# A change to a kernel

A Trainium2 kernel in raw Bass. Each change is traced through the code before it is run; then its result is given, and at the end why.

## The inputs

From the reference program:

~~~python
D_MODEL = 1024
BATCH = 1
SEQ = 512
DEPTH = 1
GDN_HEADS = 4
GDN_DK = 64
GDN_DV = 64
GDN_CONV = 4
GDN_CHUNK = 64
MOBA_HEADS = 4
MOBA_HD = 64
MOBA_BLOCK = 256
MOBA_TOPK = 3
MOBA_QCHUNK = 32
MLA_HEADS = 4
MLA_Q_LORA = 192
MLA_KV_LORA = 128
MLA_NOPE = 64
MLA_ROPE = 32
MLA_V = 64
MLA_QBLOCK = 128
ROPE_THETA = 10000.0
S5_GROUP = 16
S5_GROUPS = 16
S5_WIDTH = S5_GROUP * S5_GROUPS
S5_STATE = 64
D_FF = 2816
FFN_CONV = 3
EPS = 1e-6
GDN_W = GDN_HEADS * GDN_DV
MOBA_W = MOBA_HEADS * MOBA_HD
MLA_W = MLA_HEADS * MLA_V
D_MIX = GDN_W + MOBA_W + MLA_W + S5_WIDTH
SPLITS = (GDN_HEADS * GDN_DK, GDN_HEADS * GDN_DK, GDN_W, GDN_W, GDN_HEADS, GDN_HEADS,
          MOBA_W, MOBA_W, MOBA_W,
          MLA_Q_LORA, MLA_KV_LORA, MLA_ROPE,
          S5_WIDTH)
N_IN = sum(SPLITS)
kernel_name = 'hymba_style_hybrid_trunk'
~~~

The reference program's inputs, by name, type and shape:

~~~text
x: float32 [1, 512, 1024]
norm1_g: float32 [1, 1024]
w_in: float32 [1, 1024, 2408]
gdn_conv_w: float32 [1, 4, 768]
gdn_a_log: float32 [1, 4]
gdn_dt_bias: float32 [1, 4]
gdn_norm_g: float32 [1, 64]
mla_q_norm_g: float32 [1, 192]
mla_w_uq: float32 [1, 192, 384]
mla_kv_norm_g: float32 [1, 128]
mla_w_ukv: float32 [1, 128, 512]
s5_lam_re: float32 [1, 16, 64]
s5_lam_im: float32 [1, 16, 64]
s5_b_re: float32 [1, 16, 64, 16]
s5_b_im: float32 [1, 16, 64, 16]
s5_c_re: float32 [1, 16, 16, 64]
s5_c_im: float32 [1, 16, 16, 64]
s5_d: float32 [1, 16, 16]
s5_log_dt: float32 [1, 16]
s5_glu_w: float32 [1, 256, 256]
s5_glu_b: float32 [1, 256]
w_out: float32 [1, 1024, 1024]
norm2_g: float32 [1, 1024]
ffn_w_up: float32 [1, 1024, 5632]
ffn_conv_w: float32 [1, 3, 5632]
ffn_w_down: float32 [1, 2816, 1024]
final_norm_g: float32 [1024]
~~~

## The kernel

This version passes the check below. Parts that the changes do not touch are left out, as marked.

~~~python
import math
from contextlib import ExitStack
import numpy as np
import concourse.bass as bass
from concourse import mybir
F32 = mybir.dt.float32
F32R = mybir.dt.float32r
BF16 = mybir.dt.bfloat16
ALU = mybir.AluOpType
ACT = mybir.ActivationFunctionType
AX = mybir.AxisListType
P = 128
L = 512
TT = L // P
D = 1024
KD = D // P
H = 4
HD = 64
PAIRS = H // 2
CH = 64
NCH = L // CH
QLORA, KVLORA, ROPE, MLA_QK = 192, 128, 32, 96
G, GW, NS = 16, 16, 64
ST = G * NS // P
HALF = L // 2
DFF = 2816
JF = DFF // P
EPS = 1e-6
BIG = 1e30
ROUND = 1.5 * 2.0 ** 23
TWO_PI = (6.28125, 1.9350051879882812e-3, 3.0199159819567529e-7)
A_Q, A_K, A_V, A_Z, A_A, A_B, M_Q, M_K, M_V, C_Q, C_KV, C_KR, S_U = (
    0, 256, 512, 768, 1024, 1028, 1032, 1288, 1544, 1800, 1992, 2120, 2152)
PROJ = [
# ... lines 35 to 43 left out
LEVELS = 6
UNITS = 2 * H * TT
PN = {name: n for n, (name, _) in enumerate(PROJ)}
NPROJ = len(PROJ)
N_OUT0 = NPROJ
N_UP0 = N_OUT0 + KD
N_DOWN0 = N_UP0 + 2 * JF
RING = 4
RAW = 2
V_N1, V_N2, V_CONV, V_QN, V_KVN, V_GLUB, V_SD, V_GN, V_LRE, V_LIM, V_LDT, V_DTB, V_ALOG, V_ROWS = (
    0, 8, 16, 40, 42, 43, 45, 47, 48, 56, 64, 72, 73, 74)
_CONSTS = [("ident", 128), ("istack", 64), ("blockones", 128), ("ones", 128), ("dmask", 64),
# ... lines 56 to 61 left out
CONST_COLS = _at
def constants():
    c = np.zeros((P, CONST_COLS), np.float32)
    def put(name, a):
        c[:a.shape[0], CO[name]:CO[name] + a.shape[1]] = a
# ... lines 67 to 88 left out
    put("ropec", np.tile(np.concatenate([cos, cos]), (4, 1)))
    put("ropes", np.tile(np.concatenate([-sin, sin]), (4, 1)))
# ... lines 91 to 95 left out
def hybrid_trunk(nc, a):
    ctx = ExitStack()
    with ctx:
        def sb(name, shape, dt=F32):
            return ctx.enter_context(nc.sbuf_tensor(name, shape, dt))
        def sem(name):
            return ctx.enter_context(nc.semaphore(name))
# ... lines 103 to 118 left out
        FREE = nc.sbuf_bytes_remaining // 4 - 64
# ... lines 120 to 122 left out
        def take(name, n, at=None):
            start = top[0] if at is None else at
            if at is None:
                top[0] += n
            assert start + n <= FREE, (name, start + n, FREE)
            spans[name] = (start, n)
            return arena[:, start:start + n]
# ... lines 130 to 136 left out
        BD = {n: take("bd" + n, 2 * L).rearrange("p (c a i) -> p c a i", c=NCH, a=2) for n in bd_names}
        cp_names = ["DT", "X", "M1", "VP"]
        CP = {n: take("cp" + n, L).rearrange("p (c i) -> p c i", c=NCH) for n in cp_names}
# ... lines 140 to 147 left out
        work = [take(f"work{n}", L).rearrange("p (h t) -> p h t", h=2) for n in range(8)]
# ... lines 149 to 170 left out
        def works(n, m):
            at = spans[f"work{n}"][0]
            return arena[:, at:at + m * L]
# ... lines 174 to 185 left out
        ps = ctx.enter_context(nc.psum_tensor("ps", [P, 8 * L], F32))
        def bank(b, n=L):
            return ps[:, b * L:b * L + n]
# ... lines 189 to 201 left out
        w_used = sem("w_used")
# ... lines 203 to 274 left out
        unrot_prod = sem("s5_unrotated_products")
        xs_ready = sem("s5_states_ready")
# ... lines 277 to 304 left out
        up_tap = sem("up_first_tap")
        up_conv = sem("up_conv_done")
        up_silu = sem("up_silu_done")
        g_ready = sem("g_ready")
        g_h = sem("g_high_ready")
        g_l = sem("g_low_ready")
        down_done = sem("down_done")
# ... lines 312 to 314 left out
        def C(name, w=None, lo=0, hi=P, off=0):
            w = w or dict(_CONSTS)[name]
            return const[lo:hi, CO[name] + off:CO[name] + off + w]
# ... lines 318 to 325 left out
        def wk(t, slot, w=P):
            return t[:, slot, :].rearrange("p (k n) -> p k n", k=KD)[:, :, 0:w]
        def flat4(t):
            return t.rearrange("p c i -> p (c i)")[0:4, :]
# ... lines 330 to 334 left out
        z_ready = sem("z_silu_ready")
        gout_done = sem("gdn_output_ready")
        vp_ready = sem("beta_v_ready")
        s5mix_h = sem("s5_mix_high")
        attmix_h = sem("attention_mix_high")
        gmix_h = sem("gdn_mix_high")
        s5mix_l = sem("s5_mix_low")
        attmix_l = sem("attention_mix_low")
        gmix_l = sem("gdn_mix_low")
        y_ready_inv = sem("inverse_transposed_ready")
        out_done = sem("out_product_token_tile_done")
        down_done = sem("down_product_token_tile_done")
        mv_t = sem("moba_v_transposed")
        mv_ready = sem("moba_v_ready")
        HT_BANKS = [4, 5, 2, 3, 4, 5, 2, 3]
        YT = ps[0:64, 2 * L:4 * L].rearrange("p (c n) -> p c n", c=NCH)
        rA, rB, rC, rD = flat4(CP["X"]), flat4(CP["M1"]), moq[1][0:4, :], moq[0][0:4, :]
        def slot(n):
            return n % RING
        def arrived(n):
            extra = 16 * (len(PROJ[PN["misc"]][1]) - 1) if n % RAW == PN["misc"] % RAW and n >= PN["misc"] else 0
            return w_loaded[n % RAW], 16 * (n // RAW + 1) + extra
        EXTRA = [16 * (len(PROJ[PN["misc"]][1]) - 1) if r == PN["misc"] % RAW else 0 for r in range(RAW)]
        CONV_TILES = [PN[f"{t}{p}"] for p in range(PAIRS) for t in "qkv"]
        VALUE_TILES = [PN[f"mv{p}"] for p in range(PAIRS)]
# ... lines 360 to 365 left out
        copied = dict(freed_by)
        for p, n in enumerate(VALUE_TILES):
            freed_by[n] = (mv_ready, p + 1)
        mvT = gv[0]
        def blocks(t, c):
            return t[:, c].rearrange("p a i -> p (a i)")
        def flat(t):
            return t.rearrange("p c i -> p (c i)")
        def inverse_steps(p):
            levels = [(step, (p, l)) for l in range(1, LEVELS) for step in ("m1", "m2")]
            return [("m1", (p, 0))] + levels + [("yt", p), ("guw", p)]
        def recurrence(p):
            return [("grec", (p, c)) for c in range(NCH)] + [("gout", p), ("gouT", p)]
        def woven(chain, fill):
            out, done = [], 0
            for m, step in enumerate(chain):
                part = fill[len(fill) * m // len(chain):len(fill) * (m + 1) // len(chain)]
                if part:
                    out += part[0][0]
                out.append(step)
                for n, (before, after) in enumerate(part):
                    out += (before if n else []) + after
            return out
        def proj(*names):
            return [("proj", PN[n]) for n in names]
        ORDER = proj("q0", "k0") + [("table", 0)] + proj("v0") + [("silu", 0), ("gsq", 0)] + proj("misc")
# ... lines 392 to 408 left out
        MLA_BANKS = [5, 6, 7, 0, 1, 5, 6, 7]
        def head_of(u):
            return u // 16, (u // 4) % 4, u % 4
        SCALE = (HD ** -0.5, MLA_QK ** -0.5)
        MIX_BANK = 0
        def transposed_bank(u):
            return (7, 1)[u % 2]
# ... lines 416 to 418 left out
        VROW_DMAS = 14
# ... lines 420 to 422 left out
        def _(sp):
# ... lines 424 to 426 left out
            def load(n, r, dst, src):
                if n is not None and not (isinstance(n, int) and n < RAW):
                    sp.wait_ge(w_l, n - RAW + 1)
                sp.dma_start(dst, src).then_inc(w_loaded[r], 16)
            def load_proj(n):
                r = n % RAW
                for m, (at, col, width) in enumerate(PROJ[n][1]):
                    load(n if m == 0 else None, r, wk(w_raw, r)[:, :, at:at + width],
                         w_in_v[:, :, col:col + width])
            def load_out(k):
                load(N_OUT0 + k, (N_OUT0 + k) % RAW, w_raw[:, (N_OUT0 + k) % RAW, :], w_out_v[k])
            def load_up(i, b, e):
                load(N_UP0 + 4 * i + 2 * b + e, e, wk(w_raw, e),
                     w_up_v[:, :, bass.ds((2 * i + b) * P + e * DFF, P)])
            def load_down(k, r):
                load(N_DOWN0 + k, r, w_raw[:, r, :], w_dn_v[k])
# ... lines 443 to 448 left out
            for k in range(4):
                load_out(k)
            sp.wait_ge(xs_ready, 2 * ST)
            uq_v = a["mla_w_uq"][0].rearrange("r (h n) -> r h n", h=H)
            for k, r0, r1 in ((0, 0, P), (1, P, QLORA)):
# ... lines 454 to 466 left out
            for b in range(2):
                for e in range(2):
                    load_up(0, b, e)
            sp.wait_ge(w_used, N_UP0)
            sp.dma_start(fing, a["final_norm_g"].rearrange("(a n) -> a n", a=1).broadcast_to([P, D])).then_inc(s_fing, 16)
            with sp.Fori(1, JF // 2) as i:
# ... lines 473 to 484 left out
        def rotated_sum(pool, s):
            pool.wait_ge(rot_prod, s + 1)
            if s:
                pool.wait_ge(y_ps, s)
            pool.tensor_tensor(work[4], work[0], work[1], ALU.add).then_inc(rot_sum, 1)
            pool.tensor_tensor(work[5], work[2], work[3], ALU.subtract).then_inc(rot_sum, 1)
        @block.gpsimd
        def _(pool):
# ... lines 493 to 505 left out
            def low(n, r, s):
                pool.wait_ge(w_h, n + 1)
                pool.tensor_tensor(w_lo[:, s, :], w_raw[:, r, :], w_hi[:, s, :].bitcast(F32),
                                   ALU.subtract).then_inc(w_l, 1)
            def low_at(n):
                low(n, n % RAW, slot(n))
            pool.wait_ge(cleared, 4)
            pool.wait_ge(s_ldt, 16)
            pool.tensor_scalar(vrows[V_LDT:V_LDT + 8, :].rearrange("s (g n) -> s g n", g=2),
                               ldt[V_LDT:V_LDT + 8, :].unsqueeze(2).broadcast_to([ST, 2, NS]), 1.0, 0.0,
                               ALU.mult, ALU.add).then_inc(ldt_rows, 1)
            pool.wait_ge(ldt_rows, 1)
            for n in range(3):
                low_at(n)
            nxt = 3
            def v_blocks(p):
                pool.wait_ge(silu_done, 3 * (p + 1))
                if p:
                    pool.wait_ge(uw_ps, p)
                vv = gv[p].rearrange("p (c i) -> p c i", c=NCH)
                pool.wait_ge(bd_cleared, 1)
                for e in range(2):
                    pool.tensor_scalar(BD["Y"][64 * e:64 * e + 64, :, e, :], vv[64 * e:64 * e + 64], 1.0, 0.0,
                                       ALU.mult, ALU.add).then_inc(vbd_ready, 1)
                    pool.wait_ge(vbd_ready, 2 * p + e + 1)
            for step, arg in ORDER:
# ... lines 532 to 535 left out
                elif step == "gsq":
                    p = arg
                    if p:
                        pool.wait_ge(gkk_used, 4 * p)
                        pool.wait_ge(o_ps, NCH * p)
                    for m, (f, t) in enumerate((("DT", gq[p]), ("VP", gk[p]))):
                        pool.wait_ge(silu_done, 3 * p + m + 1)
                        pool.tensor_tensor(flat(CP[f]), t, t, ALU.mult).then_inc(gsq, 1)
                elif step == "gkk":
                    v_blocks(arg)
                elif step == "bu":
                    rotated_sum(pool, arg)
                elif step == "scan":
                    s = arg
                    pool.wait_ge(unrot_prod, s + 1)
                    pool.tensor_tensor(work[4], work[0], work[1], ALU.subtract).then_inc(xs_ready, 1)
                    pool.tensor_tensor(work[5], work[2], work[3], ALU.add).then_inc(xs_ready, 1)
            for n in range(nxt, N_UP0):
                low_at(n)
            with pool.Fori(0, JF // 2) as i:
                for b in range(2):
                    for e in range(2):
                        low(N_UP0 + 4 * i + 2 * b + e, e, 2 * b + e)
            with pool.Fori(0, 5) as i:
                for b in range(4):
                    low(N_DOWN0 + 4 * i + b, b % 2, b)
            for k in range(20, JF):
                low(N_DOWN0 + k, k % 2, k % 4)
        @block.scalar
        def _(act):
            chain = [0]
            def link(ins):
                chain[0] += 1
                ins.then_inc(act_step, 1)
                act.wait_ge(act_step, chain[0])
            act.wait_ge(vclear, 1)
            def row(r0, rows_n, src, c0=0, w=P):
                act.dma_start(vrows[r0:r0 + rows_n, c0:c0 + w], src).then_inc(s_vrows, 16)
# ... lines 574 to 587 left out
            row(V_ALOG, 1, a["gdn_a_log"], w=H)
            def use_ln_exp():
                act.preload_act_table_set("natural_log_exp_and_others")
            use_ln_exp()
# ... lines 592 to 596 left out
            link(act.activation(small[:, 4:8], small[:, 0:4], ACT.Ln, scale=1.0 / D, bias=fixed[:, 0:1]))
            act.activation(small[:, 4:8], small[:, 4:8], ACT.Exp, scale=-0.5).then_inc(xsq, 1)
            def high(n, r, s, where=None):
                sem_, val = where or arrived(n)
                act.wait_ge(sem_, val)
                if not (isinstance(n, int) and n < RING):
                    act.wait_ge(w_used, n - RING + 1)
                act.activation(w_hi[:, s, :], w_raw[:, r, :], ACT.Copy).then_inc(w_h, 1)
            def high_at(n):
                high(n, n % RAW, slot(n))
# ... lines 607 to 617 left out
            S = lambda k: s5p[:, k, :]
            act.activation(S(2), vec[:, V_LDT:V_LDT + 8], ACT.Exp).then_inc(s5_act, 1)
            act.wait_ge(s5_dve, 1)
            act.activation(S(9), S(3), ACT.Exp).then_inc(s5_act, 1)
            act.wait_ge(s5_dve, 2)
            act.activation(S(7), S(6), ACT.Sin).then_inc(s5_act, 1)
            act.activation(S(8), S(16), ACT.Sin).then_inc(s5_act, 1)
            def mix_high(pr):
                act.wait_ge(pv_done, 8 * (pr + 1))
                act.activation(hT_hi[:, 2 + pr, :], bank(MIX_BANK), ACT.Copy).then_inc(attmix_h, 1)
            nxt = 3
            COPY_TO = {"u0": su[0], "u1": su[1], "z0": gz[0], "z1": gz[1], "cq0": cq[0], "cq1": cq[1], "ckv": ckv,
                       "mq0": moq[0], "mq1": moq[1], "mk0": mok[0], "mk1": mok[1], "misc": misc}
            n_conv = 0
            for step, arg in ORDER:
# ... lines 633 to 665 left out
                elif step == "gnorm":
# ... lines 667 to 672 left out
                    act.activation(flat(CP["DT"]), flat(CP["DT"]), ACT.Exp, scale=-0.5,
                                   bias=fixed[:, 1:2]).then_inc(grn, 1)
                    act.activation(flat(CP["VP"]), flat(CP["VP"]), ACT.Exp, scale=-0.5).then_inc(grn, 1)
                elif step == "zsilu":
                    for z in range(PAIRS):
# ... lines 678 to 685 left out
                elif step == "rows" and arg == 0:
# ... lines 687 to 691 left out
                    use_ln_exp()
                    act.activation(small[0:4, 0:1], vec[0:4, V_ALOG:V_ALOG + 1], ACT.Exp).then_inc(row_act, 1)
                    link(act.activation(rB, rB, ACT.Exp, scale=-1.0))
                    act.activation(rB, rB, ACT.Ln, bias=fixed[0:4, 2:3]).then_inc(row_act, 1)
                elif step == "rows":
                    act.wait_ge(row_dve, 2)
                    act.activation(rB, rows[0:4, :], ACT.Exp).then_inc(row_act, 1)
                    act.activation(rows[96:100, :], rD, ACT.Exp).then_inc(row_act, 1)
                elif step == "gates":
                    p = arg
                    act.wait_ge(gbc, 2 * p + 1)
                    act.activation(flat(CP["M1"]), bank(2), ACT.Exp).then_inc(egam, 1)
                    act.activation(glast, bank(2).rearrange("p (c i) -> p c i", c=NCH)[:, :, CH - 1], ACT.Exp).then_inc(egam, 1)
                    act.wait_ge(gnormed, 2 * p + 2)
                    kk = gk[p].rearrange("p (c i) -> p c i", c=NCH)
# ... lines 707 to 711 left out
                    act.wait_ge(dt_arg, p + 1)
                    act.activation(flat(CP["DT"]), flat(CP["DT"]), ACT.Exp).then_inc(dt_ready, 1)
                elif step in ("m1", "yt"):
                    if step == "yt" or arg[1]:
                        act.wait_ge(yt_ps, LEVELS * (arg if step == "yt" else arg[0]) + (LEVELS if step == "yt" else arg[1]))
                        for e in range(2):
                            act.activation(BD["Y"][64 * e:64 * e + 64, :, e, :], YT[:, :, CH * e:CH * e + CH],
                                           ACT.Copy).then_inc(y_ready_inv, 1)
                elif step == "guw":
                    p = arg
                    act.wait_ge(uw_ps, p + 1)
                    act.activation(flat(CP["VP"]), bank(4), ACT.Copy).then_inc(u_ready, 1)
                    act.activation(BD["KN"].rearrange("p c a i -> p (c a i)"), ps[:, 2 * L:4 * L], ACT.Copy).then_inc(wt_ready, 1)
                elif step == "gout":
                    p = arg
                    act.wait_ge(o_ps, NCH * (p + 1))
                    act.activation(flat(CP["M1"]), bank(2), ACT.Square).then_inc(o_sq, 1)
                    act.wait_ge(o_sum, p + 1)
                    link(act.activation(onorm[:, 1], onorm[:, 0], ACT.Ln, scale=1.0 / HD, bias=fixed[:, 0:1]))
                    act.activation(onorm[:, 1], onorm[:, 1], ACT.Exp, scale=-0.5).then_inc(o_fac, 1)
                elif step == "glu" and arg == 0:
                    act.preload_act_table(ACT.Gelu_apprx_tanh)
                    for f in range(2):
                        act.wait_ge(yd_ready, f + 1)
                        act.activation(su[f], su[f], ACT.Gelu_apprx_tanh).then_inc(gelu_ready, 1)
                elif step == "glu":
                    act.preload_act_table(ACT.Sigmoid)
                    for f in range(2):
                        act.wait_ge(glu_ps, f + 1)
                        act.activation(work[f].rearrange("p h t -> p (h t)"), bank(5 + f), ACT.Sigmoid,
                                       bias=vec[:, V_GLUB + f:V_GLUB + f + 1]).then_inc(glu_sig, 1)
                    act.wait_ge(w_used, NPROJ)
                    for f in range(2):
                        act.wait_ge(mix_tmp, f + 1)
                        act.activation(hT_hi[:, 6 + f, :], su[f], ACT.Copy).then_inc(s5mix_h, 1)
                elif step == "gmix":
                    p = arg
                    act.wait_ge(gout_done, p + 1)
                    act.wait_ge(w_used, NPROJ)
                    act.activation(hT_hi[:, p, :], gz[p], ACT.Copy).then_inc(gmix_h, 1)
                elif step == "mla" and arg == 0:
# ... lines 753 to 766 left out
                    link(act.activation(mrs[1], bank(6), ACT.Ln, scale=1.0 / KVLORA, bias=fixed[:, 0:1]))
                    act.activation(mrs[0], mrs[0], ACT.Exp, scale=-0.5).then_inc(mla_rn, 1)
                    act.activation(mrs[1], mrs[1], ACT.Exp, scale=-0.5).then_inc(mla_rn, 1)
                elif step == "mla" and arg == 1:
                    for pair in range(2):
# ... lines 772 to 779 left out
                        act.activation(k96[0:64, 2 * pair, :], bank(b)[0:64], ACT.Copy).then_inc(mla_ev, 1)
                        act.activation(k96[0:64, 2 * pair + 1, :], bank(b)[64:128], ACT.Copy).then_inc(mla_ev, 1)
                    act.wait_ge(krot, 1)
                    for h in range(1, H):
                        act.activation(k96[64:96, h, :], k96[64:96, 0, :], ACT.Copy).then_inc(kcopy, 1)
                    for m in range(2):
                        act.wait_ge(mla_ps, 7 + m)
                        act.activation(mlav[:, 2 * m:2 * m + 2, :].rearrange("p t n -> p (t n)"), bank(MLA_BANKS[6 + m]),
                                       ACT.Copy).then_inc(mla_ev, 1)
                elif step == "att_s":
                    u = arg
                    if u < 0:
                        act.preload_act_table(ACT.Exp)
                        act.wait_ge(w_l, N_OUT0 + RAW + 2)
                    if u + 1 < UNITS:
                        m, h, t = head_of(u + 1)
                        act.wait_ge(sc_max, u + 2)
                        if u >= 1:
                            act.wait_ge(pT_ps, u)
                        act.activation(prob[(u + 1) % 2][:, 0:P * (t + 1)], bank(5 + (u + 1) % 2, P * (t + 1)), ACT.Exp,
                                       bias=smx[:, 1, u + 1:u + 2], scale=SCALE[m],
                                       accum_out=smx[:, 2, u + 1:u + 2]).then_inc(p_exp, 1)
                elif step == "att_t":
                    u = arg
                    if 0 <= u < UNITS:
# ... lines 805 to 814 left out
            def up_split(i, b):
                for e in range(2):
                    n = N_UP0 + 4 * i + 2 * b + e
                    high(n, e, 2 * b + e, (w_loaded[e], 16 * (N_UP0 // 2 + 2 * i + b + 1) + EXTRA[e]))
            up_split(0, 0)
            use_ln_exp()
            def token_norm(t, ready, squared, col):
                act.wait_ge(ready, t + 1)
                act.activation(junk, x_sb[:, t, :], ACT.Square, accum_out=stat[:, col + t:col + t + 1]).then_inc(squared, 1)
                act.wait_ge(squared, 2 * t + 1)
                link(act.activation(stat[:, col + 4 + t:col + 5 + t], stat[:, col + t:col + t + 1], ACT.Ln,
                                    scale=1.0 / D, bias=fixed[:, 0:1]))
                act.activation(stat[:, col + 4 + t:col + 5 + t], stat[:, col + 4 + t:col + 5 + t], ACT.Exp,
                               scale=-0.5).then_inc(squared, 1)
            act.wait_ge(w_used, N_UP0 - 1)
            for t in range(TT):
                token_norm(t, x2_ready, x2_sq, 0)
# ... lines 832 to 834 left out
            def up_evac(i, b):
                j = 2 * i + b
                act.wait_ge(w_used, N_UP0 + 2 * j + 2)
                if not (isinstance(j, int) and j < 2):
                    act.wait_ge(g_ready, j - 1)
                for e in range(2):
                    act.activation(conv[2 * b + e], bank(2 * b + e), ACT.Copy,
                                   scale=taps[:, 2, e * JF + j, :]).then_inc(up_tap, 1)
                act.wait_ge(up_conv, 2 * j + 1)
                act.activation(conv[2 * b], conv[2 * b], ACT.Silu).then_inc(up_silu, 1)
            act.preload_act_table(ACT.Silu)
# ... lines 846 to 848 left out
            up_evac(0, 1)
            up_split(1, 1)
            up_evac(1, 0)
            with act.Fori(2, JF // 2) as i:
                up_split(i, 0)
                up_evac(i - 1, 1)
                up_split(i, 1)
                up_evac(i, 0)
            def g_high(k, s):
                act.activation(hT_hi[:, s, :], g_sb[:, k, :], ACT.Copy).then_inc(g_h, 1)
            for k in range(2):
                high(N_DOWN0 + k, k, k, (w_loaded[k], 16 * (N_DOWN0 // 2 + 1) + EXTRA[k]))
            up_evac(JF // 2 - 1, 1)
            act.wait_ge(w_used, N_DOWN0)
            for k in range(4):
                if k == 0:
                    act.wait_ge(g_ready, JF)
                g_high(k, k)
                if k >= 2:
                    high(N_DOWN0 + k, k % 2, k, (w_loaded[k % 2], 16 * (N_DOWN0 // 2 + k // 2 + 1) + EXTRA[k % 2]))
            with act.Fori(1, 5) as i:
                for b in range(4):
                    act.wait_ge(w_used, N_DOWN0 + 4 * i + b - RING + 1)
                    g_high(4 * i + b, b)
                    high(N_DOWN0 + 4 * i + b, b % 2, b,
                         (w_loaded[b % 2], 16 * (N_DOWN0 // 2 + 2 * i + b // 2 + 1) + EXTRA[b % 2]))
            for k in range(20, JF):
                act.wait_ge(w_used, N_DOWN0 + k - RING + 1)
                g_high(k, k % 4)
                high(N_DOWN0 + k, k % 2, k % 4, (w_loaded[k % 2], 16 * (N_DOWN0 // 2 + k // 2 + 1) + EXTRA[k % 2]))
            use_ln_exp()
            for t in range(TT):
                token_norm(t, x3_ready, x3_sq, 8)
        @block.vector
        def _(dve):
            chain = [0]
            def link(ins):
                chain[0] += 1
                ins.then_inc(dve_step, 1)
                dve.wait_ge(dve_step, chain[0])
            S = lambda k: s5p[:, k, :]
# ... lines 890 to 894 left out
            dve.wait_ge(vec_t, 3)
            dve.tensor_copy(taps[:].rearrange("p t j a -> p (t j a)"), bank(3, 6 * JF)).then_inc(vec_r, 1)
            dve.wait_ge(xsq, 1)
            for t in range(TT):
                dve.tensor_scalar(x_sb[:, t, :], x_sb[:, t, :], small[:, 4 + t:5 + t], None, ALU.mult).then_inc(xn, 1)
            dve.wait_ge(vec_r, 1)
            for k in range(KD):
                dve.wait_ge(hT_h, k + 1)
                dve.scalar_tensor_tensor(hT_lo[:, k, :], bank(HT_BANKS[k]), vec[:, V_N1 + k:V_N1 + k + 1],
                                         hT_hi[:, k, :].bitcast(F32), ALU.mult, ALU.subtract).then_inc(hT_l, 1)
            dve.tensor_scalar(S(0), vec[:, V_LRE:V_LRE + 8], -1e-4, None, ALU.min)
            link(dve.tensor_copy(S(1), vec[:, V_LIM:V_LIM + 8]))
# ... lines 907 to 916 left out
            link(dve.scalar_tensor_tensor(S(16), S(6), -1.0, S(6), ALU.mult, ALU.max))
            dve.tensor_scalar(S(16), S(16), -1.0, math.pi / 2, ALU.mult, ALU.add).then_inc(s5_dve, 1)
            link(dve.tensor_tensor(S(12), S(0), S(0), ALU.mult))
            link(dve.tensor_tensor(S(13), S(1), S(1), ALU.mult))
# ... lines 921 to 964 left out
            def conv_taps(p, j, m, n):
                dst = (gq, gk, gv)[j][p]
                dve.wait_ge(conv0, m + 1)
                for tap, back in ((2, 1), (1, 2), (0, 3)):
                    col = V_CONV + 6 * tap + 2 * j + p
                    ins = dve.scalar_tensor_tensor(dst[:, back:], bank(n % 2)[:, 0:L - back], vec[:, col:col + 1],
                                                   dst[:, back:], ALU.mult, ALU.add)
                    if back < 3:
                        link(ins)
                ins.then_inc(conv_done, 1)
            def y_plus_d(f):
                dve.wait_ge(y_ps, 4 * f + 4)
                dve.scalar_tensor_tensor(su[f], su[f], vec[:, V_SD + f:V_SD + f + 1], bank(7), ALU.mult,
                                         ALU.add).then_inc(yd_ready, 1)
            def mix_low(pr):
                dve.wait_ge(attmix_h, 1 + pr)
                dve.tensor_tensor(hT_lo[:, 2 + pr, :], bank(MIX_BANK), hT_hi[:, 2 + pr, :].bitcast(F32),
                                  ALU.subtract).then_inc(attmix_l, 1)
            def tokc(q, p, e=None):
                v = tok if e is None else tok[64 * e:64 * e + 64]
                return v[:, :, q, p:p + 1].broadcast_to([P if e is None else 64, NCH, CH])
            def half(t, e):
                return t[64 * e:64 * e + 64]
            def ps3(b):
                return bank(b).rearrange("p (c i) -> p c i", c=NCH)
            n_conv = 0
            n_state = 0
            for step, arg in ORDER:
# ... lines 993 to 1008 left out
                elif step == "rows" and arg == 0:
# ... lines 1010 to 1020 left out
                    dve.tensor_tensor(rD.rearrange("p (c i) -> p c i", c=NCH), gam[:, :, CH - 1:CH].broadcast_to([4, NCH, CH]),
                                      gam, ALU.subtract).then_inc(row_dve, 1)
                elif step == "rows":
                    dve.wait_ge(row_act, 5)
                    dve.tensor_tensor(rows[64:68, :], rC, rB, ALU.mult).then_inc(row_dve, 1)
                elif step == "gates":
# ... lines 1027 to 1038 left out
                    dve.scalar_tensor_tensor(CP["DT"], CP["DT"], 0.0, C("dmask").unsqueeze(1).broadcast_to([P, NCH, CH]),
                                             ALU.min, ALU.add).then_inc(dt_arg, 1)
                    for e in range(2):
                        dve.tensor_tensor(half(BD["QD"], e)[:, :, e, :], half(gq[p], e).rearrange("p (c i) -> p c i", c=NCH),
# ... lines 1043 to 1066 left out
                elif step == "m1":
# ... lines 1068 to 1071 left out
                    if l == 0:
                        dve.wait_ge(m1_ready, LEVELS * p + 1)
                        dve.tensor_tensor(CP["X"], istack.unsqueeze(1).broadcast_to([P, NCH, CH]), CP["M1"],
                                          ALU.subtract).then_inc(x_ready, 1)
                elif step == "m2":
                    p, l = arg
                    dve.wait_ge(m2_ps, (LEVELS - 1) * p + l)
                    dve.tensor_tensor(CP["X"], CP["X"], ps3(4), ALU.subtract).then_inc(x_ready, 1)
                elif step == "grec":
                    p, c = arg
                    if c:
                        dve.wait_ge(ws_ps, 7 * p + c)
                        dve.wait_ge(u_ready, p + 1)
                        dve.tensor_tensor(vnew[:, c % 2, :], CP["VP"][:, c, :], bank(4, HD), ALU.subtract).then_inc(vnew_ready, 1)
                    if c < NCH - 1:
                        dve.wait_ge(kv_ps, 7 * p + c + 1)
# ... lines 1088 to 1090 left out
                                dve.wait_ge(o_ps, NCH * p)
                            dve.tensor_copy(state[:, 0, :], kv).then_inc(state_ready, 1)
                        else:
                            dve.wait_ge(o_ps, NCH * p + c)
                            dve.scalar_tensor_tensor(state[:, c % 2, :], state[:, 1 - c % 2, :], glast[:, c:c + 1], kv,
                                                     ALU.mult, ALU.add).then_inc(state_ready, 1)
                        n_state += 1
                        dve.wait_ge(state_ready, n_state)
                elif step == "gout":
                    p = arg
                    dve.wait_ge(o_sq, p + 1)
                    dve.reduce_sum(onorm[:, 0], CP["M1"], axis=AX.X).then_inc(o_sum, 1)
                    dve.wait_ge(o_fac, p + 1)
                    for e in range(2):
                        dve.tensor_tensor(half(BD["QD"], e)[:, :, e, :], half(ps3(2), e),
                                          half(onorm, e)[:, 1, :].unsqueeze(2).broadcast_to([64, NCH, HD]),
                                          ALU.mult).then_inc(o_norm, 1)
                elif step == "gouT":
                    p = arg
                    dve.wait_ge(oT_ps, p + 1)
                    dve.wait_ge(z_ready, p + 1)
                    dve.scalar_tensor_tensor(gz[p], bank(4), vec[:, V_GN:V_GN + 1], gz[p], ALU.mult,
                                             ALU.mult).then_inc(gout_done, 1)
                elif step == "bu":
                    s = arg
                    dve.wait_ge(bu_ps, s + 1)
                    if s:
                        dve.wait_ge(xs_ready, 2 * s)
                    c2 = cosT[:, s:s + 1, :].broadcast_to([P, 2, HALF])
                    s2 = sinT[:, s:s + 1, :].broadcast_to([P, 2, HALF])
# ... lines 1121 to 1124 left out
                    dve.tensor_tensor(work[2], bui, c2, ALU.mult)
                    dve.tensor_tensor(work[3], bur, s2, ALU.mult).then_inc(rot_prod, 1)
                elif step == "scan":
                    s = arg
                    mag = S(9)[:, s:s + 1].broadcast_to([P, HALF])
                    for e in range(2):
                        dve.wait_ge(rot_sum, 2 * s + 1 + e)
                        dve.tensor_tensor_scan(work[6 + e][:, 0, :], mag, work[4 + e][:, 0, :], 0.0, ALU.mult, ALU.add).then_inc(dve_step, 1)
                        chain[0] += 1
                    dve.wait_ge(dve_step, chain[0])
# ... lines 1135 to 1138 left out
                    dve.scalar_tensor_tensor(s5c[:, 2:3], wr, ce, s5c[:, 0:1], ALU.mult, ALU.subtract)
                    link(dve.scalar_tensor_tensor(s5c[:, 3:4], wr, se, s5c[:, 1:2], ALU.mult, ALU.add))
                    for e in range(2):
                        ins = dve.tensor_tensor_scan(work[6 + e][:, 1, :], mag, work[4 + e][:, 1, :], s5c[:, 2 + e:3 + e],
                                                     ALU.mult, ALU.add)
                    link(ins)
                    c2 = cosT[:, s:s + 1, :].broadcast_to([P, 2, HALF])
                    s2 = sinT[:, s:s + 1, :].broadcast_to([P, 2, HALF])
                    dve.tensor_tensor(work[0], work[6], c2, ALU.mult)
                    dve.tensor_tensor(work[1], work[7], s2, ALU.mult)
                    dve.tensor_tensor(work[2], work[6], s2, ALU.mult)
                    dve.tensor_tensor(work[3], work[7], c2, ALU.mult).then_inc(unrot_prod, 1)
                    if s == ST // 2:
                        y_plus_d(0)
                elif step == "glu" and arg == 0:
                    y_plus_d(1)
                elif step == "glu":
                    dve.wait_ge(w_used, NPROJ)
                    dve.wait_ge(glu_ps, 2)
                    for f in range(2):
                        dve.wait_ge(glu_sig, f + 1)
                        dve.tensor_tensor(su[f], su[f], work[f].rearrange("p h t -> p (h t)"), ALU.mult).then_inc(mix_tmp, 1)
                    for f in range(2):
                        dve.wait_ge(mix_tmp, f + 1)
                        dve.wait_ge(s5mix_h, f + 1)
                        dve.tensor_tensor(hT_lo[:, 6 + f, :], su[f], hT_hi[:, 6 + f, :].bitcast(F32), ALU.subtract).then_inc(s5mix_l, 1)
                elif step == "gmix":
                    p = arg
                    dve.wait_ge(gout_done, p + 1)
                    dve.wait_ge(gmix_h, p + 1)
                    dve.tensor_tensor(hT_lo[:, p, :], gz[p], hT_hi[:, p, :].bitcast(F32), ALU.subtract).then_inc(gmix_l, 1)
                elif step == "mla" and arg == 0:
                    for m, (t, g, f) in enumerate(((cq[0], V_QN, mrs[0]), (cq[1][0:64], V_QN + 1, mrs[0][0:64]), (ckv, V_KVN, mrs[1]))):
                        dve.wait_ge(mla_rn, 1 if m < 2 else 2)
                        n_ = t.shape[0]
                        dve.scalar_tensor_tensor(t, t, vec[0:n_, g:g + 1], f, ALU.mult, ALU.mult).then_inc(mla_n, 1)
                elif step == "mla" and arg == 1:
# ... lines 1176 to 1183 left out
                    link(dve.tensor_tensor(rope2[0:32], misc[32:64], C("ropes", lo=32, hi=64), ALU.mult))
                    dve.tensor_tensor(k96[64:96, 0, :], rope1[0:32], rope2[0:32], ALU.add).then_inc(krot, 1)
                elif step == "att_s":
                    u = arg
# ... lines 1188 to 1199 left out
                elif step == "att_t":
                    if arg % 8 == 0 and arg > 0:
                        mix_low(arg // 8 - 1)
            def summed(t, done, all_done):
                if t < TT - 1:
                    dve.wait_ge(done, t + 1)
                else:
                    dve.wait_ge(w_used, all_done)
                for hf in range(2):
                    xs = x_sb[:, t, L * hf:L * hf + L]
                    ins = dve.tensor_tensor(xs, xs, bank(2 * t + hf), ALU.add)
                return ins
            def normed(t):
                dve.wait_ge(x2_ready, t + 1)
                dve.wait_ge(x2_sq, 2 * t + 2)
                dve.tensor_scalar(norm2[:, t, :], x_sb[:, t, :], stat[:, 4 + t:5 + t], None, ALU.mult).then_inc(n2_ready, 1)
# ... lines 1216 to 1222 left out
            for k in range(KD):
                dve.wait_ge(h2_h, k + 1)
                dve.scalar_tensor_tensor(hT_lo[:, k, :], bank(k), vec[:, V_N2 + k:V_N2 + k + 1],
                                         hT_hi[:, k, :].bitcast(F32), ALU.mult, ALU.subtract).then_inc(h2_l, 1)
            def up(i, b):
                j = 2 * i + b
                for e in range(2):
                    t = conv[2 * b + e]
                    dve.wait_ge(up_tap, 2 * j + e + 1)
                    dve.scalar_tensor_tensor(t[:, 1:], bank(2 * b + e)[:, 0:L - 1], taps[:, 1, e * JF + j, :], t[:, 1:],
                                             ALU.mult, ALU.add).then_inc(up_mid, 1)
                    dve.wait_ge(up_mid, 2 * j + e + 1)
                    dve.scalar_tensor_tensor(t[:, 2:], bank(2 * b + e)[:, 0:L - 2], taps[:, 0, e * JF + j, :], t[:, 2:],
                                             ALU.mult, ALU.add).then_inc(up_conv, 1)
                dve.wait_ge(up_conv, 2 * j + 2)
                dve.wait_ge(up_silu, j + 1)
                dve.tensor_tensor(g_sb[:, j, :], conv[2 * b], conv[2 * b + 1], ALU.mult).then_inc(g_ready, 1)
            with dve.Fori(0, JF // 2) as i:
                for b in range(2):
                    up(i, b)
            def g_low(k, s):
                dve.wait_ge(g_h, k + 1)
                dve.tensor_tensor(hT_lo[:, s, :], g_sb[:, k, :], hT_hi[:, s, :].bitcast(F32), ALU.subtract).then_inc(g_l, 1)
            dve.wait_ge(g_ready, JF)
            with dve.Fori(0, 5) as i:
                for b in range(4):
                    g_low(4 * i + b, b)
            for k in range(20, JF):
                g_low(k, k % 4)
            dve.wait_ge(s_fing, 16)
            def final(t):
                dve.wait_ge(x3_sq, 2 * t + 2)
                dve.scalar_tensor_tensor(x_sb[:, t, :], x_sb[:, t, :], stat[:, 12 + t:13 + t], fing, ALU.mult,
                                         ALU.mult).then_inc(y_ready, 1)
            for t in range(TT):
                summed(t, down_done, N_DOWN0 + JF).then_inc(x3_ready, 1)
                if t:
                    final(t - 1)
            final(TT - 1)
        @block.tensor
        def _(pe):
            def mm(out, lhsT, rhs, start=True, stop=True):
                return pe.matmul(out, lhsT, rhs, start=start, stop=stop)
# ... lines 1266 to 1273 left out
            for k in range(KD):
# ... lines 1275 to 1281 left out
                ins.then_inc(hT_t, 1)
            def split_products(out, lhs, rhs, first, last):
                ins = None
                for m, (l_, r_) in enumerate(((0, 0), (1, 0), (0, 1))):
                    ins = mm(out, lhs[l_], rhs[r_], start=first and m == 0, stop=last and m == 2)
                return ins
            def weights(s, cols=slice(0, D)):
                return w_hi[:, s, cols], w_lo[:, s, cols]
            def project(n):
                s = slot(n)
                pe.wait_ge(w_l, n + 1)
                if n >= 2:
                    pe.wait_ge(*freed_by[n - 2])
                for k in range(KD):
                    if n == 0:
                        pe.wait_ge(hT_l, k + 1)
                    ins = split_products(bank(n % 2), weights(s, slice(P * k, P * k + P)),
                                         (hT_hi[:, k, :], hT_lo[:, k, :]), k == 0, k == KD - 1)
                ins.then_inc(w_used, 1)
            def col(b, c, w=CH):
                return ps[:, b * L + w * c:b * L + w * c + w]
            def s5_y(s):
                pe.wait_ge(xs_ready, 2 * s + 2)
                if s == 4:
                    pe.wait_ge(yd_ready, 1)
                if s == 0:
                    pe.wait_ge(bc_ready, 3)
                q = 32 * (s % 4)
                out = ps[q:q + 32, 7 * L:8 * L]
                mm(out, ct[:, 0, s, :], work[4].rearrange("p h t -> p (h t)"), True, False)
                mm(out, ct[:, 1, s, :], work[5].rearrange("p h t -> p (h t)"), False, True).then_inc(y_ps, 1)
            def inverse_transposed(p, l):
                pe.wait_ge(x_ready, LEVELS * p + l + 1)
                if l == 0:
                    pe.wait_ge(vp_ready, p + 1)
                for c in range(NCH):
                    ins = pe.transpose(YT[:, c, :], CP["X"][:, c], ident)
                ins.then_inc(yt_ps, 1)
# ... lines 1320 to 1515 left out
                    def pv(u):
                        m, h, t = head_of(u)
                        pe.wait_ge(pT_ready, u + 1)
                        if u % 8 == 0 and u:
                            pe.wait_ge(attmix_l, u // 8)
                        e = h % 2
                        v_ = mov if m == 0 else mlav
                        out = ps[64 * e:64 * e + 64, MIX_BANK * L + P * t:MIX_BANK * L + P * t + P]
                        for k in range(t + 1):
                            ins = mm(out, v_[:, k, HD * h:HD * h + HD], probT[u % 2][:, k, :], k == 0, k == t)
                        ins.then_inc(pv_done, 1)
# ... lines 1527 to 1534 left out
                            pe.wait_ge(pT_ready, u - 1)
                        for k in range(t + 1):
                            at = transposed_bank(u) * L + P * k
                            ins = pe.transpose(ps[:, at:at + P], prob[u % 2][:, P * k:P * k + P], ident)
                        ins.then_inc(pT_ps, 1)
                        if u + 2 < UNITS:
                            score(u + 2)
                        if u:
                            pv(u - 1)
                    else:
                        pv(UNITS - 1)
            def tokens_out(k, s, left, first, last, done):
                for t in range(TT):
                    tk = slice(P * t, P * t + P)
                    for hf in range(2):
                        ins = split_products(bank(2 * t + hf), (hT_hi[:, left, tk], hT_lo[:, left, tk]),
                                             weights(s, slice(L * hf, L * hf + L)), first, last)
                    if last and t < TT - 1:
                        ins.then_inc(done, 1)
                ins.then_inc(w_used, 1)
            pe.wait_ge(s5mix_l, 2)
            pe.wait_ge(attmix_l, 4)
            pe.wait_ge(gmix_l, PAIRS)
            for k in range(KD):
                pe.wait_ge(w_l, N_OUT0 + k + 1)
                tokens_out(k, slot(N_OUT0 + k), k, k == 0, k == KD - 1, out_done)
            pe.wait_ge(x2_ready, TT)
            pe.wait_ge(n2_ready, TT)
            for k in range(KD):
                for t in range(TT):
                    ins = pe.transpose(ps[:, k * L + P * t:k * L + P * t + P], norm2[:, t, P * k:P * k + P], ident)
                ins.then_inc(h2_t, 1)
            def up(i, b):
                for e in range(2):
                    n = N_UP0 + 4 * i + 2 * b + e
                    pe.wait_ge(w_l, n + 1)
                    if not isinstance(i, int):
                        pe.wait_ge(up_conv, 4 * i + 2 * b + e - 3)
                    for k in range(KD):
                        if isinstance(i, int) and i == b == e == 0:
                            pe.wait_ge(h2_l, k + 1)
                        ins = split_products(bank(2 * b + e), weights(2 * b + e, slice(P * k, P * k + P)),
                                             (hT_hi[:, k, :], hT_lo[:, k, :]), k == 0, k == KD - 1)
                    ins.then_inc(w_used, 1)
            for b in range(2):
                up(0, b)
            with pe.Fori(1, JF // 2) as i:
                for b in range(2):
                    up(i, b)
            def down(k, s):
                pe.wait_ge(w_l, N_DOWN0 + k + 1)
                pe.wait_ge(g_l, k + 1)
                tokens_out(k, s, s, isinstance(k, int) and k == 0, isinstance(k, int) and k == JF - 1, down_done)
            for k in range(4):
                down(k, k)
            with pe.Fori(1, 5) as i:
                for b in range(4):
                    down(4 * i + b, b)
            for k in range(20, JF):
                down(k, k % 4)
_INS = ["x", "norm1_g", "w_in", "gdn_conv_w", "gdn_a_log", "gdn_dt_bias", "gdn_norm_g", "mla_q_norm_g",
        "mla_w_uq", "mla_kv_norm_g", "mla_w_ukv", "s5_lam_re", "s5_lam_im", "s5_b_re", "s5_b_im",
        "s5_c_re", "s5_c_im", "s5_d", "s5_log_dt", "s5_glu_w", "s5_glu_b", "w_out", "norm2_g",
        "ffn_w_up", "ffn_conv_w", "ffn_w_down", "final_norm_g"]
def kernel(**inputs):
# ... lines 1600 to 1605 left out
    for name in _INS:
        arr = _np.ascontiguousarray(inputs[name])
        arrays[f"in_{name}"] = arr
        aps[name] = nc.dram_tensor(f"in_{name}", arr.shape, _mybir.dt.from_np(arr.dtype), kind="ExternalInput").ap()
    arrays["constants"] = constants()
    aps["constants"] = nc.dram_tensor("constants", (P, CONST_COLS), F32, kind="ExternalInput").ap()
    aps["out"] = nc.dram_tensor("out", (1, L, D), F32, kind="ExternalOutput").ap()
# ... lines 1613 to 1616 left out
~~~

## The check

Each version is built for the chip and then run in the instruction-level simulator with its race detector on. The run must end, and the outputs must be finite and agree with the reference within bounds. A version can fail by a data race, a semaphore race, a deadlock, NaN or inf, wrong values, a read of memory that it has not written, or a refusal by the build. The simulator fills memory that was never written with NaN and refuses most reads of bytes that still belong to an earlier tile. The race detector takes semaphore waits and drains, with what follows from them, as order. Queue order serves between TensorE's matmuls and transposes, except in the row-tile case below; on another engine it does not order a compute instruction's write after an earlier compute instruction's read, whatever the distance. It also counts as data races, when nothing orders them, two engines on one PSUM bank and 32-partition quadrant, reads included; two matmuls from different row tiles of one tiling mode into one bank and quadrant; and two Pool instructions in which different Q7 cores both read or both write the same 16 partitions, the cores being counted from each operand's start partition. A wait on an engine's compute instruction covers its earlier compute instructions. Most reads of SBUF or PSUM bytes last written under another tensor's name are refused, padding included.

## Change 1, to the kernel above

~~~diff
--- before.py
+++ after.py
@@ -344,6 +344,7 @@
         y_ready_inv = sem("inverse_transposed_ready")
         out_done = sem("out_product_token_tile_done")
         down_done = sem("down_product_token_tile_done")
+        h2_used = sem("h2_tile_used")
         mv_t = sem("moba_v_transposed")
         mv_ready = sem("moba_v_ready")
         HT_BANKS = [4, 5, 2, 3, 4, 5, 2, 3]
@@ -375,7 +376,7 @@
             levels = [(step, (p, l)) for l in range(1, LEVELS) for step in ("m1", "m2")]
             return [("m1", (p, 0))] + levels + [("yt", p), ("guw", p)]
         def recurrence(p):
-            return [("grec", (p, c)) for c in range(NCH)] + [("gout", p), ("gouT", p)]
+            return [("grec", (p, c)) for c in range(NCH)] + [("gout", p), ("gfac", p), ("gouT", p)]
         def woven(chain, fill):
             out, done = [], 0
             for m, step in enumerate(chain):
@@ -545,11 +546,6 @@
                     v_blocks(arg)
                 elif step == "bu":
                     rotated_sum(pool, arg)
-                elif step == "scan":
-                    s = arg
-                    pool.wait_ge(unrot_prod, s + 1)
-                    pool.tensor_tensor(work[4], work[0], work[1], ALU.subtract).then_inc(xs_ready, 1)
-                    pool.tensor_tensor(work[5], work[2], work[3], ALU.add).then_inc(xs_ready, 1)
             for n in range(nxt, N_UP0):
                 low_at(n)
             with pool.Fori(0, JF // 2) as i:
@@ -726,6 +722,8 @@
                     p = arg
                     act.wait_ge(o_ps, NCH * (p + 1))
                     act.activation(flat(CP["M1"]), bank(2), ACT.Square).then_inc(o_sq, 1)
+                elif step == "gfac":
+                    p = arg
                     act.wait_ge(o_sum, p + 1)
                     link(act.activation(onorm[:, 1], onorm[:, 0], ACT.Ln, scale=1.0 / HD, bias=fixed[:, 0:1]))
                     act.activation(onorm[:, 1], onorm[:, 1], ACT.Exp, scale=-0.5).then_inc(o_fac, 1)
@@ -789,7 +787,7 @@
                 elif step == "att_s":
                     u = arg
                     if u < 0:
-                        act.preload_act_table(ACT.Exp)
+                        use_ln_exp()
                         act.wait_ge(w_l, N_OUT0 + RAW + 2)
                     if u + 1 < UNITS:
                         m, h, t = head_of(u + 1)
@@ -858,14 +856,15 @@
                 act.activation(hT_hi[:, s, :], g_sb[:, k, :], ACT.Copy).then_inc(g_h, 1)
             for k in range(2):
                 high(N_DOWN0 + k, k, k, (w_loaded[k], 16 * (N_DOWN0 // 2 + 1) + EXTRA[k]))
+            for k in range(4):
+                act.wait_ge(g_ready, k + 1)
+                act.wait_ge(h2_used, k + 1)
+                g_high(k, k)
             up_evac(JF // 2 - 1, 1)
-            act.wait_ge(w_used, N_DOWN0)
             for k in range(4):
-                if k == 0:
-                    act.wait_ge(g_ready, JF)
-                g_high(k, k)
                 if k >= 2:
                     high(N_DOWN0 + k, k % 2, k, (w_loaded[k % 2], 16 * (N_DOWN0 // 2 + k // 2 + 1) + EXTRA[k % 2]))
+            act.wait_ge(g_ready, JF)
             with act.Fori(1, 5) as i:
                 for b in range(4):
                     act.wait_ge(w_used, N_DOWN0 + 4 * i + b - RING + 1)
@@ -1100,6 +1099,8 @@
                     p = arg
                     dve.wait_ge(o_sq, p + 1)
                     dve.reduce_sum(onorm[:, 0], CP["M1"], axis=AX.X).then_inc(o_sum, 1)
+                elif step == "gfac":
+                    p = arg
                     dve.wait_ge(o_fac, p + 1)
                     for e in range(2):
                         dve.tensor_tensor(half(BD["QD"], e)[:, :, e, :], half(ps3(2), e),
@@ -1148,6 +1149,9 @@
                     dve.tensor_tensor(work[1], work[7], s2, ALU.mult)
                     dve.tensor_tensor(work[2], work[6], s2, ALU.mult)
                     dve.tensor_tensor(work[3], work[7], c2, ALU.mult).then_inc(unrot_prod, 1)
+                    dve.wait_ge(unrot_prod, s + 1)
+                    dve.tensor_tensor(work[4], work[0], work[1], ALU.subtract).then_inc(xs_ready, 1)
+                    dve.tensor_tensor(work[5], work[2], work[3], ALU.add).then_inc(xs_ready, 1)
                     if s == ST // 2:
                         y_plus_d(0)
                 elif step == "glu" and arg == 0:
@@ -1237,14 +1241,18 @@
                 dve.wait_ge(up_conv, 2 * j + 2)
                 dve.wait_ge(up_silu, j + 1)
                 dve.tensor_tensor(g_sb[:, j, :], conv[2 * b], conv[2 * b + 1], ALU.mult).then_inc(g_ready, 1)
-            with dve.Fori(0, JF // 2) as i:
+            with dve.Fori(0, JF // 2 - 1) as i:
                 for b in range(2):
                     up(i, b)
+            up(JF // 2 - 1, 0)
             def g_low(k, s):
                 dve.wait_ge(g_h, k + 1)
                 dve.tensor_tensor(hT_lo[:, s, :], g_sb[:, k, :], hT_hi[:, s, :].bitcast(F32), ALU.subtract).then_inc(g_l, 1)
+            for k in range(4):
+                g_low(k, k)
+            up(JF // 2 - 1, 1)
             dve.wait_ge(g_ready, JF)
-            with dve.Fori(0, 5) as i:
+            with dve.Fori(1, 5) as i:
                 for b in range(4):
                     g_low(4 * i + b, b)
             for k in range(20, JF):
@@ -1544,8 +1552,11 @@
                     else:
                         pv(UNITS - 1)
             def tokens_out(k, s, left, first, last, done):
-                for t in range(TT):
+                down_first = first and done is down_done
+                for t in (0, 2, 3, 1) if down_first else range(TT):
                     tk = slice(P * t, P * t + P)
+                    if down_first and t == 1:
+                        pe.wait_ge(up_conv, 2 * JF)
                     for hf in range(2):
                         ins = split_products(bank(2 * t + hf), (hT_hi[:, left, tk], hT_lo[:, left, tk]),
                                              weights(s, slice(L * hf, L * hf + L)), first, last)
@@ -1568,19 +1579,23 @@
                 for e in range(2):
                     n = N_UP0 + 4 * i + 2 * b + e
                     pe.wait_ge(w_l, n + 1)
-                    if not isinstance(i, int):
+                    if not isinstance(i, int) or i:
                         pe.wait_ge(up_conv, 4 * i + 2 * b + e - 3)
                     for k in range(KD):
                         if isinstance(i, int) and i == b == e == 0:
                             pe.wait_ge(h2_l, k + 1)
                         ins = split_products(bank(2 * b + e), weights(2 * b + e, slice(P * k, P * k + P)),
                                              (hT_hi[:, k, :], hT_lo[:, k, :]), k == 0, k == KD - 1)
+                        if isinstance(i, int) and i == JF // 2 - 1 and b == e == 1 and k < 4:
+                            ins.then_inc(h2_used, 1)
                     ins.then_inc(w_used, 1)
             for b in range(2):
                 up(0, b)
-            with pe.Fori(1, JF // 2) as i:
+            with pe.Fori(1, JF // 2 - 1) as i:
                 for b in range(2):
                     up(i, b)
+            for b in range(2):
+                up(JF // 2 - 1, b)
             def down(k, s):
                 pe.wait_ge(w_l, N_DOWN0 + k + 1)
                 pe.wait_ge(g_l, k + 1)
~~~

### Trace

1. The hunks in order.
 - Semaphore `h2_used` is added.
 - `recurrence(p)` gains `("gfac", p)` between `gout` and `gouT`, so its chain grows from 10 to 11 steps.
 - Pool loses its `scan` branch: the wait on `unrot_prod` and the two writes to `work[4]`, `work[5]` that increment `xs_ready`.
 - ACT splits `gout`; the Ln and Exp on `onorm` move to `gfac`.
 - ACT's `att_s` preload becomes `use_ln_exp()`.
 - ACT's tail runs `g_high(0..3)` before the last `up_evac`, gated by `g_ready` and `h2_used`, and moves the `g_ready, JF` wait.
 - DVE splits `gout`; the bank 2 scaling into `BD["QD"]` moves to `gfac`.
 - DVE gains the two `work` combines in `scan`.
 - DVE peels `up(10, 0)` and `up(10, 1)`, with `g_low(0..3)` between them.
 - PE's first down tile visits t in order 0, 2, 3, 1, with a wait on `up_conv` 44 before t = 1.
 - PE peels `up(10, b)`, with `h2_used` increments.

2. `h2_used` is created by `sem(...)` in the same scope as its neighbours and is a new name. Only PE increments it and only ACT waits on it. The skill gives 256 semaphores per core; the full list is partly left out, so the total cannot be formed.

3. Is `gfac` consistent across engines? ACT's `gout` squares bank 2 into `CP["M1"]` (`o_sq`). DVE waits `o_sq` p+1, reduces and increments `o_sum`. ACT's `gfac` waits `o_sum` p+1, does Ln (linked), then Exp with `o_fac`. DVE's `gfac` waits `o_fac` p+1. Every wait stays with its work. Pool, ACT, DVE and PE iterate the same ORDER, and each wait points to the same or an earlier step, so the split adds no cycle.

4. Can a fill item land between `gout` and `gfac` and disturb bank 2 or `onorm`? `woven` divides the fill by `len(chain)`, so positions shift. Bank 2 already holds the o products while the `grec` steps run with fill between them, and the DVE read merely comes later. The printed `bu`, `scan` and `proj` bodies touch banks 0, 1, 5, 6 and 7, and work tiles; none names bank 2 or `onorm`. The ORDER lines and PE's gdn bodies are left out, and no printed line brings a conflict.

5. The Pool-to-DVE move, s = 0. DVE's four products end with `work[3]` incrementing `unrot_prod` to 1. `dve.wait_ge(unrot_prod, s + 1)` covers the three earlier products too, which closes the read-after-write on `work[0..3]`. Writing `work[4]` and `work[5]` comes after the scans that read them: `link(ins)` waits on the second scan of the last pair, hence on all of them. Pool's own write in `rotated_sum` was waited for by `rot_sum` 2s+1+e.

6. Middle trip, s = 4. DVE's `bu` waits `xs_ready` 8, now its own increments from scan 3, earlier on its queue. That covers its reads of `work[0..3]` before it rewrites them. Pool's `rotated_sum(4)` waits `rot_prod` 5 and `y_ps` 4. PE's `s5_y(3)` waited for `xs_ready` 8 and reads `work[4]`, `work[5]` before that `y_ps`, so Pool's overwrite is ordered after both the DVE write and the PE read. DVE's combine at s = 4 then follows through `rot_sum`. `y_plus_d(0)` waits `y_ps` 4, needing only scan 3, so no cycle arises with `s5_y(4)` waiting on `yd_ready` 1.

7. Last trip, s = 7: `xs_ready` reaches 16, which is SP's `2 * ST`. `work[0]` and `work[1]` are next written by ACT's sigmoid, which waits on `glu_ps`, while `y_plus_d(1)` waits on `y_ps` 8, behind `xs_ready` 16. The operands are fp32 SBUF tensors of equal shape on one partition start, legal on VectorE. `xs_ready` has a single incrementing engine, as before.

8. The `att_s` preload: the skill's ScalarE page puts exp and ln together in `natural_log_exp_and_others`, with copy as filler in every set. The Exp of the scores is thus served.

9. PE's peeled up. `not isinstance(i, int) or i` gives no wait for i = 0 and 37, 38, 39, 40 for i = 10. `up_conv` index 4i+2b+e+1 for i = 9 gives the same 37 to 40, so each bank's previous reader is done. The loop now covers i = 1..9, and the weights' counts n+1 are unchanged.

10. `h2_used`: for b = e = 1 and k = 0..3, the third matmul of each k increments it; `w_used` sits on k = 7's instruction. That third product reads `hT_lo[k]`, and the first two read `hT_hi[k]`. It is the final up group, so value k+1 means all readers of slot k have finished, earlier groups included, since the skill has MATMULs complete in program order.

11. ACT's early `g_high(k)`: it waits `g_ready` k+1 (DVE wrote `g_sb[k]`) and `h2_used` k+1 (the overwrite of `hT_hi[k]`). Does PE reach that point without ACT's later work? Tile N_UP0+43 was split in ACT's loop at i = 10 through `up_split(i, 1)`. PE's `up_conv` 40 comes from `up(9, 1)` on DVE, fed by `up_evac(9, 1)` in that same loop. Both precede `g_high`, so ACT is not waiting on itself.

12. The removed `act.wait_ge(w_used, N_DOWN0)`: `up_evac(10, 1)` waits `N_UP0 + 44`, which is N_DOWN0. The two `high` calls left after it also carry their own w_used waits, N_DOWN0-1 and N_DOWN0.

13. DVE's tail: loop i = 0..9, then `up(10, 0)`, whose `up_silu` 21 comes from `up_evac(10, 0)`. `g_low(k)` waits `g_h` k+1, which transitively orders the `g_sb[k]` write (through ACT's `g_ready`) and PE's reads of `hT_lo[k]` (through `h2_used`). Then `up(10, 1)` needs `up_tap` 43 and 44 from ACT after its four `g_high`, which do not depend on `g_low`. `g_ready` 22 follows. `Fori(1, 5)` continues at k = 4 with `g_h` 5, so the counts line up.

14. The first down tile's banks. t = 0 writes banks 0 and 1, last read in `up(10, 0)`. PE waited `g_l` 1, and DVE waited `up_conv` 42 before `g_low(0)`; ACT's reads are covered by `up_tap` 41 and 42, awaited by DVE. t = 2, 3 use banks 4 to 7, last read at the `h2_l` stage that PE awaited. Does t = 1 collide in banks 2 and 3? `pe.wait_ge(up_conv, 2 * JF)` is 44, after both e's second taps, with `up_tap` 43 and 44 before them. It closes.

15. Could that PE wait deadlock? `up_conv` 44 needs `up_evac(10, 1)`, which needs `w_used` N_DOWN0 (all ups, done) and `g_ready` 20 (j = 19, done). Neither needs a down tile. `down(0)` also needs `w_l` N_DOWN0+1, from the two `high` calls issued ahead and Pool's `low`. No cycle.

16. Each bank still starts accumulation with its own first matmul at k = 0, and order across t does not mix banks. `done is down_done` keeps the out projection on `range(TT)`. At k = 21 the order is 0..3, so `down_done` still counts tiles in order. From tile 4 on, `g_high` waits `w_used` N_DOWN0+1 and up, incremented by t = 1's last matmul in the first tile, which covers the whole tile.

17. No fault was found. The riskiest new access is the early overwrite of `hT_hi[:, 0:4]` while the last up products run; `act.wait_ge(h2_used, k + 1)` closes it, and `up_conv` 44 closes the bank 2 and 3 overlap. Residual doubt lies in the left-out weave around `gfac`. The forecast is that the version passes.

Verdict before the run: it passes the check (chance of passing: 86 in 100).

### Result

The version passed the check.

## Why change 1 passed

A near version failed with a data race:

~~~text
PsumBankConflict: PSUM bank conflict (core 0): Activation READ(ps) and the earlier PE WRITE(ps) both use PSUM bank 2, partitions 0-31, and nothing orders them: the earlier instruction is PE instruction #2585 and engine Activation is only synchronized with PE instructions through #2578.
Prior Instruction I-4767 :  PE Matmult out=[dt.float32@ps_set+1024:[[4096, 128], [1, 512]]] in=[dt.float32r@w_hi_set:[[4096, 128], [1, 512]], dt.float32r@hT_hi_set+128:[[4096, 128], [1, 128]]] start_tensor_calc=True stop_tensor_calc=False tile_size=(128, 128) tile_position=(0, 0) 
[cut]
~~~

From that version to this one:

~~~diff
--- before.py
+++ after.py
@@ -1553,6 +1553,9 @@
                         pv(UNITS - 1)
             def tokens_out(k, s, left, first, last, done):
-                for t in range(TT):
+                down_first = first and done is down_done
+                for t in (0, 2, 3, 1) if down_first else range(TT):
                     tk = slice(P * t, P * t + P)
+                    if down_first and t == 1:
+                        pe.wait_ge(up_conv, 2 * JF)
                     for hf in range(2):
                         ins = split_products(bank(2 * t + hf), (hT_hi[:, left, tk], hT_lo[:, left, tk]),
~~~

The riskiest place is the first down tile. `g_low(0)` to `g_low(3)` now run before `up(JF // 2 - 1, 1)`, so `g_l` reaches 1 while ACT and DVE still have to read banks 2 and 3 for the last up pair: `bank(2 * b + e)` with b = 1. `down(0, 0)` waits only on `w_l` and `g_l`, and t = 1 writes banks 2 and 3.

The line that keeps it right is `pe.wait_ge(up_conv, 2 * JF)`, reached before t = 1. The value 44 comes after both second taps in those banks, and each follows the `up_tap` of ACT's read. Banks 0 and 1 are covered by `g_l` 1, behind `up_conv` 42; banks 4 to 7 are not used by up.

The near version keeps `range(TT)` and has no such wait. Its message names that pair: an ACT read of `ps` bank 2 against a PE matmul whose output starts at element 1024 (2 × 512), with `hT_hi_set+128` (128 columns, t = 1) as stationary operand and `w_hi_set` (512 columns) as moving. Those are the reads of ACT's last `up_evac` and the t = 1 product of the first down tile, as `start_tensor_calc=True` shows.

The rule is in the message and in the skill's PSUM page: two engines on one bank and quadrant must be ordered; on trn2 an overlap raises `PSUM_COLLISION`. The near version on a chip: not run.

The trace in hindsight. Step 14 decided it: "t = 1 collide in banks 2 and 3?" is the near version's fault, closed by the `up_conv` 44 wait.

Step 10 is false in "the third product reads `hT_lo[k]`, and the first two read `hT_hi[k]`" only if the operand sides are swapped; `(0, 0), (1, 0), (0, 1)` with `rhs` as (`hT_hi`, `hT_lo`) bears it out. The counts 37 to 40, 42, 44 and N_UP0 + 44 recount correctly.

Step 4 rested on left-out ORDER lines and PE bodies; the pass settles for the simulator the doubt about `gfac`.

To carry over. When a tile's operands are made ready earlier by reordering, check for each PSUM bank it writes that the last reader on every other engine is still ordered before it, since the old wait may have given that order only through later work.
